# A change to a kernel

A Trainium2 kernel in raw Bass for eight cores. Each change is traced through the code before it is run; then its result is given, and at the end why.

## The inputs

From the reference program:

~~~python
D_MODEL = 1024
BATCH = 8
SEQ = 4096
DEPTH = 2
DEC_BATCH = 8
DEC_SEQ = 32
PAST_LEN = 4096
CHUNK = 64
N_EVEN = (DEPTH + 1) // 2
N_ODD = DEPTH // 2
POOL_GROUPS = 4
POOL_WINDOWS = (2, 4, 8, 16)
POOL_WIDTH = D_MODEL // 2
POOL_GROUP_DIM = POOL_WIDTH // POOL_GROUPS
POOL_HIST = max(POOL_WINDOWS) - 1
ATT_WIDTH = D_MODEL // 2
ATT_HEADS = 8
ATT_HEAD_DIM = ATT_WIDTH // ATT_HEADS
LEFT_CHUNKS = 8
BAND = LEFT_CHUNKS * CHUNK
REL_CLIP = 128
ML_WIDTH = D_MODEL
ML_HEADS = 4
ML_HEAD_DIM = ML_WIDTH // ML_HEADS
EVEN_IN = 2 * POOL_WIDTH + 4 * ATT_WIDTH
ODD_IN = 5 * ML_WIDTH + 2 * ML_HEADS
RMS_EPS = 1e-6
LN_EPS = 1e-6
def setup_inputs(seed: int = 0) -> dict:
    key = jax.random.key(seed)
    ks = jax.random.split(key, 20)
    nrm = jax.random.normal
    f32 = jnp.float32
    cache_rows = min(BAND, PAST_LEN)
    b_i = 0.1 * nrm(ks[16], (N_ODD, ML_HEADS), f32)
    b_f = jnp.linspace(3.0, 6.0, ML_HEADS, dtype=f32)[None, :] + 0.1 * nrm(ks[17], (N_ODD, ML_HEADS), f32)
    return {
        "x_prompt": nrm(ks[0], (BATCH, SEQ, D_MODEL), f32),
        "x_sample": nrm(ks[1], (DEC_BATCH, DEC_SEQ, D_MODEL), f32),
        "cache_pool": nrm(ks[2], (N_EVEN, DEC_BATCH, POOL_HIST, POOL_WIDTH), f32),
        "cache_k": nrm(ks[3], (N_EVEN, DEC_BATCH, cache_rows, ATT_HEADS, ATT_HEAD_DIM), f32),
        "cache_v": nrm(ks[4], (N_EVEN, DEC_BATCH, cache_rows, ATT_HEADS, ATT_HEAD_DIM), f32),
        "state_C": 0.05 * nrm(ks[5], (N_ODD, DEC_BATCH, ML_HEADS, ML_HEAD_DIM, ML_HEAD_DIM), f32),
        "state_n": 0.5 * jnp.abs(nrm(ks[6], (N_ODD, DEC_BATCH, ML_HEADS, ML_HEAD_DIM), f32)),
        "state_m": nrm(ks[7], (N_ODD, DEC_BATCH, ML_HEADS), f32),
        "norm_pre": 1.0 + 0.05 * nrm(ks[8], (DEPTH, D_MODEL), f32),
        "norm_post": 1.0 + 0.05 * nrm(ks[9], (DEPTH, D_MODEL), f32),
        "w_in_even": nrm(ks[10], (N_EVEN, D_MODEL, EVEN_IN), f32) * D_MODEL ** -0.5,
        "w_pool_mix": nrm(ks[11], (N_EVEN, POOL_GROUPS, POOL_GROUP_DIM, POOL_GROUP_DIM), f32) * POOL_GROUP_DIM ** -0.5,
        "pool_scale": 1.0 + 0.1 * nrm(ks[12], (N_EVEN, POOL_WIDTH), f32),
        "rel_bias": 0.5 * nrm(ks[13], (N_EVEN, ATT_HEADS, 2 * REL_CLIP + 1), f32),
        "w_out_even": nrm(ks[14], (N_EVEN, POOL_WIDTH + ATT_WIDTH, D_MODEL), f32) * (POOL_WIDTH + ATT_WIDTH) ** -0.5,
        "w_in_odd": nrm(ks[15], (N_ODD, D_MODEL, ODD_IN), f32) * D_MODEL ** -0.5,
        "b_gate_odd": jnp.concatenate([b_i, b_f], axis=-1),
        "mlstm_norm": 1.0 + 0.05 * nrm(ks[18], (N_ODD, ML_WIDTH), f32),
        "w_out_odd": nrm(ks[19], (N_ODD, ML_WIDTH, D_MODEL), f32) * ML_WIDTH ** -0.5,
    }
~~~

## The kernel

This version passes the check below. Parts that the changes do not touch are left out, as marked.

~~~python
import numpy as np
from contextlib import ExitStack
import concourse.bass as bass
import concourse.mybir as mybir
from concourse.bass_utils import run_bass_kernel_spmd
F32 = mybir.dt.float32
BF16 = mybir.dt.bfloat16
ALU = mybir.AluOpType
AF = mybir.ActivationFunctionType
AX = mybir.AxisListType
D = 1024
T = 4096
NS = 32
NMT = 8
# ... lines 15 to 17 left out
class Sig:
# ... lines 19 to 24 left out
        self.layer = 0
# ... lines 26 to 30 left out
    def tick(self, *key):
        self.n += self.by
        self.marks[self.flat(key)] = self.n
        return self.sem, self.by
    def at(self, *key):
        if "second" not in self.marks:
            return self.sem, 1
        return self.sem, self.marks[self.flat(key)]
    def in_layer(self, layer, *key):
        if "second" not in self.marks:
            return self.sem, 1
        return self.sem, self.marks[(layer,) + self.flat(key)[1:]]
    def now(self):
        return self.sem, self.n
# ... lines 45 to 48 left out
    def wait_ge(self, sem, value):
        if self.met.get(sem.name, 0) < value:
            self.met[sem.name] = value
            self.e.wait_ge(sem, value)
class Banks:
    def __init__(self, marks, ring, layer=0):
        self.marks = marks
        self.layer = layer
        self.size = ring
        self.area = {}
        self.before = {}
# ... lines 60 to 62 left out
        self.before[key] = [self.held[a] for a in areas if a in self.held]
# ... lines 64 to 77 left out
SIGNALS = (
    "pe_hT", "pe_bank", "pe_S", "pe_pv", "pe_attT", "pe_out", "pe_kT", "pe_ro", "pe_upd", "pe_outT",
    "a_sq", "a_h", "a_bank", "a_tanh", "a_exp", "a_e4", "a_post", "a_kT", "a_m", "a_C", "a_hc", "a_ctr",
    "v_const", "v_e4", "v_hT", "v_V", "v_gate", "v_pool", "v_mix", "v_PT", "v_nrm", "v_atk", "v_att", "v_y", "v_res",
    "v_m", "v_wv", "v_S", "v_st", "v_C", "v_out", "v_oT", "v_sg",
# ... lines 83 to 94 stand in the diff
def parts(m, j):
    return [p for p in GROUPS[j] if m or p[0] >= 0]
def groups_of(m):
    return [(hp, j) for hp in range(4) for j in range(5) if parts(m, j)]
def l0_order(banks):
    order = []
    later = []
    def step(*s):
        order.append(s)
# ... lines 104 to 114 left out
        kind = item[0]
# ... lines 116 to 121 left out
        if kind in ("gp", "ga"):
# ... lines 123 to 133 left out
        items = []
# ... lines 135 to 138 left out
        for kind in ("k", "q", "u", "ga", "gp"):
# ... lines 140 to 147 left out
    def spread_pool(m, items):
        at = min(2, len(items))
        items.insert(at, ("call", ("pool", m)))
        for g in range(4):
            at = min(at + (2 if g < 3 else 5), len(items))
            items.insert(at, ("call", ("pooled", m, g)) + ((("hist", m),) if g == 3 and m < NMT - 1 else ()))
    def sample_items():
        items = [("pool_p", NMT - 1, 0), ("s_hT",)] + [("s_feat", kind) for kind in ("q", "k", "u", "ga", "gp")]
        items.append(("call", ("s_cv",)))
# ... lines 157 to 162 stand in the diff
    def round_items(r):
        items = []
        new = in_proj(r + 1) if r + 1 < NMT else []
# ... lines 166 to 183 left out
        if r >= 1:
            first = items.index(("hT", g0 + 3)) + 1 if r + 1 < NMT else 6 if r < NMT else 0
# ... lines 186 to 192 stand in the diff
    for g in (0, 1):
        step("sq", g)
        step("h", g)
# ... lines 196 to 198 left out
    for r in range(-1, NMT):
        items = round_items(r)
# ... lines 201 to 225 left out
            pending.append((r, hp, j))
        while items:
# ... lines 228 to 233 stand in the diff
    step("s_pool")
    for g in range(4):
        step("s_pooled", g)
# ... lines 237 to 240 left out
    items = round_items(NMT)
    for hp in range(4):
# ... lines 243 to 246 left out
        if hp < 3:
            banks.fill(("S", "s", hp + 1, 0), "S")
            step("s_qk", hp + 1)
# ... lines 250 to 255 stand in the diff
    while later:
        passed()
# ... lines 258 to 279 left out
def l1_order(banks):
    order = []
# ... lines 282 to 290 left out
    def put(s):
        kind = s[0]
        if kind in ("hT", "kT", "outT", "ctr", "cin"):
            banks.ring(s)
        elif kind in DENSE and s not in banks.area:
            lead(s)
        elif kind in ("S", "gT"):
            banks.fill(s, "S")
        elif kind == "ro":
            banks.fill(s, "ro")
        elif kind == "upd":
            banks.fill(s, "S" if s[2] % 2 else "upd")
        order.append(s)
        if kind in DENSE:
            passed()
        if kind == "gate":
            for n, name in ((1, "g1"), (2, "g2"), (9, "gT"), (10, "g4")):
                after(n, (name, s[1]))
        elif kind == "k" and s[2] == 1:
            after(1, ("kT", s[1]))
        elif kind == "z":
            after(1, ("zg", s[1], s[2]))
        elif kind == "upd" and s[2] % 2 == 1:
            nxt = pos(s[1]) + 1
            if s[1] != "s" and nxt < len(CHUNKS) and tile_of(CHUNKS[nxt]) == tile_of(s[1]):
                after(1, ("cb", CHUNKS[nxt], s[2] // 2))
        elif kind == "g4" and s[1] != "s" and s[1]:
            for hh in range(4):
                after(1 + hh // 2, ("cb", 4 * s[1], hh))
        elif kind == "out":
            after(1, ("y",) + s[1:])
            if s[2] == 1:
                after(1, ("rms", s[1]))
                after(3, ("res", s[1]))
# ... lines 325 to 327 left out
    def load(n):
        return [("ld", CHUNKS[n])] if n < len(CHUNKS) else []
    def prep(n, what):
        return [(what, CHUNKS[n])] if n < len(CHUNKS) else []
# ... lines 332 to 334 left out
        items = [("k", c, 0), ("k", c, 1), ("o", c, 0)]
# ... lines 336 to 342 left out
    def steps(c, p, pp, items):
# ... lines 344 to 356 left out
        if p is not None:
# ... lines 358 to 371 left out
            out[rest[1]][0].append(("hc", p, 1))
            for k in range(4):
# ... lines 374 to 388 stand in the diff
        items = dense(c, pp)
        at = steps(c, p, pp, items)
        for s in items:
            lead(s)
            for x in at[s][0]:
                put(x)
            put(s)
            for x in at[s][1]:
# ... lines 397 to 404 stand in the diff
            put(("hT", 0))
            order.extend(prep(3, "h") + load(5) + prep(4, "sq"))
            put(("hT", 1))
# ... lines 408 to 446 left out
def build_nc(marks):
    nc = bass.Bass("TRN2", target_bir_lowering=False)
    def din(name, shape):
        return nc.dram_tensor(name, shape, F32, kind="ExternalInput").ap()
    def dout(name, shape):
        return nc.dram_tensor(name, shape, F32, kind="ExternalOutput").ap()
    xp = din("xp", [T, D])
# ... lines 454 to 460 left out
    gpre = din("gpre", [128, 2, 8])
    gpost = din("gpost", [128, 2, D])
# ... lines 463 to 470 left out
    ident = din("ident", [128, 128])
    w1in = din("w1in", [128, 8, 5128])
    w1out = din("w1out", [128, 8, D])
    bgate = din("bgate", [128, 8])
    gmlT = din("gmlT", [128, 8])
    tri = din("tri", [128, 128])
# ... lines 477 to 490 left out
    x1d = nc.dram_tensor("x1d", [T, D], F32, kind="Internal").ap()
    x1sd = nc.dram_tensor("x1sd", [NS, D], F32, kind="Internal").ap()
    with ExitStack() as st:
# ... lines 494 to 502 stand in the diff
            for s in S.values():
                marks[("fence", layer, s.name)] = s.n
                s.layer = layer + 1
        with ExitStack() as st0:
            def sb0(name, shape, dt=F32):
                return st0.enter_context(nc.sbuf_tensor(name, shape, dt))
            def ps0(name, shape, dt=F32):
# ... lines 510 to 525 stand in the diff
            mixedT = sb0("mixedT", [128, 12, 512], BF16)
            ex = sb0("ex", [128, 3, 2, 512], BF16)
            tg = sb0("tg", [128, 2, 512])
            rr = sb0("rr", [128, 512])
            rcp = sb0("rcp", [128, 4, 2])
            atk = sb0("atk", [128, 2, 512], BF16)
# ... lines 532 to 540 stand in the diff
            corr_t = sb0("corr_t", [128, 4, 16])
            twos = sb0("twos", [128, 64], BF16)
            nhalf = sb0("nhalf", [128, 1])
            nb = sb0("nb", [128, 8, 2])
            ms = sb0("ms", [128, 40])
            rs = sb0("rs", [128, 40])
# ... lines 547 to 552 stand in the diff
            uTs = tg[:, 0, 128:320].rearrange("p (g t) -> p g t", g=4)
            qTs = tg[:, 0, 320:384].bitcast(BF16).rearrange("p (g t) -> p g t", g=4)
# ... lines 555 to 573 left out
            gs_all = [(m, hp, j) for m in range(NMT) for hp, j in groups_of(m)]
            ex_slot = {k: n % 3 for n, k in enumerate(gs_all)}
            ex_prev = {k: gs_all[n - 3] if n >= 3 else None for n, k in enumerate(gs_all)}
            def bank(key):
# ... lines 578 to 583 stand in the diff
                if g == 3:
                    return tA[:].rearrange("p a f -> p (a f)")[:, 0:D]
                return xr[:, g % 2, :]
# ... lines 587 to 590 left out
            def pe0(e):
# ... lines 592 to 601 left out
                def feat(key, out, kind, c, rhs):
                    co = W0_COL[kind] + c * 128
# ... lines 604 to 606 left out
                def tok(key, kind, lhs, nt):
                    co = W0_COL[{"kt": "k", "ut": "u"}.get(kind, kind)]
# ... lines 609 to 750 left out
            def act0(e):
# ... lines 752 to 766 left out
                for s in order:
# ... lines 768 to 840 left out
                    elif kind == "kTc":
                        q.wait_ge(*S["pe_hT"].at(s))
                        src = bank(s).bitcast(BF16).rearrange("p (k t) -> p k t", k=8)[:, 0:4, :]
# ... lines 844 to 847 left out
                    elif kind == "s_feat":
                        src = bank(s)[:, 0:4 * NS].rearrange("p (c t) -> p c t", c=4)
# ... lines 850 to 880 left out
            def dve0(e):
# ... lines 882 to 889 left out
                def pooled(m, g, ut, n, first):
                    w = POOLW[g]
                    last = ut[:, g, :]
                    if g < 2:
                        base, lo, k, i = 16 - (w - 1), -(w - 1), 1, 0
                        while k < w:
# ... lines 896 to 901 left out
                            last, base, k, i = tA[:, i % 2, :], 0, 2 * k, i + 1
                        q.wait_ge(*S["v_pool"].now())
                    else:
                        q.wait_ge(*S["g_sum"].at(m, g))
                        last = tB[:, 0 if g == 2 else 1, :]
# ... lines 907 to 935 left out
                    e.tensor_tensor(out=mixedT[:, 4 + hp, 0:NS], in0=pN[:, 0:NS], in1=rrs, op=ALU.mult).then_inc(*S["v_att"].tick("s", hp))
# ... lines 937 to 945 left out
                e.tensor_copy(out=identb[:], in_=identf[:]).then_inc(*S["v_const"].tick("identb"))
# ... lines 947 to 949 left out
                    e.tensor_scalar(out=pscale_t[:], in0=pscale_t[:], scalar1=0.5, scalar2=None, op0=ALU.mult).then_inc(*S["v_const"].tick("pscale"))
# ... lines 951 to 955 left out
                def gate(s):
# ... lines 957 to 969 left out
                def hT_out(key, out, nt, *ev):
                    q.wait_ge(*S["pe_hT"].at(key))
                    src = bank(key).bitcast(BF16).rearrange("p (k t) -> p k t", k=8)[:, :, 0:nt]
# ... lines 973 to 975 left out
                for s in order:
# ... lines 977 to 1013 left out
                    elif kind == "qk":
# ... lines 1015 to 1026 left out
                        e.tensor_tensor(out=x, in0=x, in1=t, op=ALU.mult).then_inc(*S["v_PT"].tick(s[1:]))
                    elif kind == "norm":
                        norm(*s[1:])
                    elif kind == "attT":
# ... lines 1031 to 1033 left out
                            q.wait_ge(*S["pe_out"].at("out", 4 * m - 5, 1))
                        e.tensor_copy(out=mixedT[:, att_chunk(m, hp), :], in_=bank(s).bitcast(BF16)[:, 0:512]).then_inc(*S["v_att"].tick(m, hp))
                        B.emptied(s, S["v_att"], m, hp)
# ... lines 1037 to 1047 stand in the diff
                        y(s[1], s[2], 128 if s[1] != "s" else NS)
                    elif kind == "s_hT":
                        q.wait_ge(*S["v_gate"].now())
                        hT_out(s, hTs[:, :, :], NS, "s")
                    elif kind == "s_feat" and s[1] in ("gp", "ga"):
                        q.wait_ge(*S["a_tanh"].at(s))
                        q.wait_ge(*S["v_nrm"].at("rg", NMT - 2, 3))
                        src = bank(s)[:, 0:4 * NS].rearrange("p (c t) -> p c t", c=4)
                        e.scalar_tensor_tensor(out=gpTs if s[1] == "gp" else gaTs, in0=tgs[:, 0 if s[1] == "gp" else 1, :, :], scalar=1.0, in1=src,
                                               op0=ALU.add, op1=ALU.mult).then_inc(*S["v_gate"].tick(s))
                        B.emptied(s, S["v_gate"], *s)
                    elif kind == "s_tok" and s[1] == "V":
                        q.wait_ge(*S["pe_bank"].at(s))
# ... lines 1061 to 1065 left out
                    elif kind == "s_mix":
                        q.wait_ge(*S["pe_bank"].at(s))
                        q.wait_ge(*S["v_gate"].at("s_feat", "gp"))
                        q.wait_ge(*S["pe_out"].at("out", 4 * NMT - 5, 1))
# ... lines 1070 to 1082 left out
                        e.tensor_tensor(out=x, in0=x, in1=ES[0:NS, h0:h0 + 2, 4, :], op=ALU.mult).then_inc(*S["v_PT"].tick("s", hp))
# ... lines 1084 to 1087 left out
            def pool0(e):
                q = Seq(e)
                def sums(m, g, ut, n):
# ... lines 1091 to 1094 left out
                    last = ut[:, g, :]
# ... lines 1096 to 1100 left out
                    while k < w:
# ... lines 1102 to 1107 left out
                        last, base, k, i = tB[:, i % 2, :], 0, 2 * k, i + 1
# ... lines 1109 to 1127 left out
                for kind in ("V", "k", "q", "u", "ga", "gp"):
                    co = W0_COL[kind]
# ... lines 1130 to 1135 left out
                e.dma_start(out=wmixb[:], in_=wmix).then_inc(*S["d_wmix"].tick(0))
                for s in order:
# ... lines 1138 to 1151 left out
                    elif s[0] == "s_x":
                        q.wait_ge(*S["a_h"].at(4 * NMT - 1))
                        e.dma_start(out=ckb, in_=ck.rearrange("(b p) f -> p b f", p=128)).then_inc(*S["d_ck"].tick(0))
                        rstd("s", NS, 32)
                    elif s[0] == "s_cv":
                        q.wait_ge(*S["pe_pv"].at(NMT - 2, 3, 4))
                        for blk in range(4):
# ... lines 1159 to 1168 stand in the diff
                        sums("s", 3, uTs, NS)
                    elif s[0] == "rms":
                        post("s", NS, 0)
                fence(q, 0)
            def sp0(e):
                q = Seq(e)
                for s in order:
                    kind = s[0]
                    if kind == "ld":
# ... lines 1178 to 1180 left out
                        e.dma_start(out=rows(g), in_=xp[g * 128:(g + 1) * 128, :]).then_inc(*rows_sig(g).tick(g))
                        if g == 0:
                            e.dma_start(out=identf[:], in_=ident).then_inc(*S["d_ident"].tick(0))
                            e.dma_start(out=gpre_t[:], in_=gpre).then_inc(*S["d_gpre"].tick(0))
                    if kind == "V" and s[1] == 0 and s[2] == 0:
                        for dst, src in ((pscale_t[:], pscale), (corr_t[:], corr), (gpost_t[:], gpost[:, 0, :])):
                            e.dma_start(out=dst, in_=src).then_inc(*S["d_const"].tick("all"))
                        e.dma_start(out=nb[:], in_=biasT[:, :, 2, 0:2]).then_inc(*S["d_small"].tick(0))
                        e.dma_start(out=maskf, in_=mask5[:, 0:5:4, :]).then_inc(*S["d_mask"].tick(0))
                        q.wait_ge(*S["d_wV"].at(0))
                        for p in range(2):
                            e.dma_start(out=biasf[:, 4 * p:4 * p + 4, :, :], in_=biasT[:, 4 * p:4 * p + 4, 0:2, :]).then_inc(*S["d_bias"].tick(p))
                    elif kind == "V" and s[1] == NMT - 1:
                        j = s[2]
                        q.wait_ge(*S["a_bank"].at(s))
                        e.dma_start(out=o_v_p[j * 128:(j + 1) * 128, :], in_=ostg[:, 0, :]).then_inc(*S["d_o0"].tick("v", j))
                    elif kind == "kt":
                        j = s[2]
                        q.wait_ge(*S["a_bank"].at(s))
                        e.dma_start(out=o_k_p[j * 128:(j + 1) * 128, :], in_=ostg[:, 1, :]).then_inc(*S["d_o1"].tick("k", j))
                    elif kind == "pool_p":
                        q.wait_ge(*S["a_bank"].at(s))
# ... lines 1203 to 1220 stand in the diff
                        q.wait_ge(*S["pe_bank"].at("pool_p", NMT - 1, 0))
                        e.dma_start(out=tA[0:15, 0, 0:512], in_=cpool).then_inc(*S["d_bias"].tick("cpool"))
                        e.dma_start(out=biasS_sb, in_=biasS.rearrange("p h d q -> p (h d q)")).then_inc(*S["d_bias"].tick("s"))
                    elif kind == "s_tok":
                        which = s[1]
                        q.wait_ge(*S["a_bank"].at(s))
                        if which == "ut":
                            e.dma_start(out=o_pool_s, in_=ostg[17:32, 0, :]).then_inc(*S["d_o0"].tick("pool_s"))
                        elif which == "kt":
                            e.dma_start(out=o_k_s, in_=ostg[0:NS, 1, :]).then_inc(*S["d_o1"].tick("k_s"))
                        else:
                            e.dma_start(out=o_v_s, in_=ostg[0:NS, 0, :]).then_inc(*S["d_o0"].tick("v_s"))
                    elif kind == "res":
                        q.wait_ge(*S["v_res"].at("s"))
                        e.dma_start(out=x1sd, in_=xr[0:NS, 0, :]).then_inc(*S["d_x1s"].tick("out"))
# ... lines 1236 to 1243 left out
        with ExitStack() as st1:
            def sb1(name, shape, dt=F32):
# ... lines 1246 to 1256 stand in the diff
            ktok = sb1("ktok", [128, 3, D], BF16)
            kT = sb1("kT1", [128, 2, 8, 128], BF16)
# ... lines 1259 to 1266 left out
            outm = sb1("outm", [128, D], BF16)
            outT = sb1("outT", [128, 8, 128], BF16)
            xq = sb1("xq1", [128, 2, D])
# ... lines 1270 to 1279 stand in the diff
            mall = sb1("mall", [4, 2, 5])
            Mt = sb1("Mt", [4, 4])
# ... lines 1282 to 1285 left out
            bgc = sb1("bgc", [36, 1])
# ... lines 1287 to 1308 left out
            def sl2(c):
                return pos(c) % 2
# ... lines 1311 to 1318 left out
            def par(r):
                return 1 if r == "s" else r % 2
            def pe1(e):
# ... lines 1322 to 1331 left out
                def project(s, half):
                    kind = s[0]
                    if half == 0:
# ... lines 1335 to 1344 stand in the diff
                            out, lhs, rhs = ring(s)[:, 0:n], W1["q"][:, kc, s[2] * 128:(s[2] + 1) * 128], hT[:, kc, 0:n]
                        elif kind == "gate":
                            n = 4 * 128 if s[1] != "s" else NS
                            out, lhs, rhs = ring(s)[0:36, 0:n], Wg[:, kc, :], hT[:, kc, 0:n]
                        else:
                            nt = rows_of(s[1])
                            t0 = in_tile(s[1]) * 128
                            lhs = outT[:, kc, 0:nt] if kind == "out" else hT[:, kc, t0:t0 + nt]
                            out, rhs = ring(s)[0:nt, :], W1[kind][:, kc, s[2] * 512:(s[2] + 1) * 512]
# ... lines 1354 to 1360 stand in the diff
                        project(s[1], 0)
                    elif kind in ("q", "gate", "k", "v", "o", "z", "out"):
# ... lines 1363 to 1371 left out
                    elif kind == "gT":
# ... lines 1373 to 1382 left out
                        e.matmul(out=pS[:, 32:32 + nj], lhsT=ones4[:, :], rhs=ddg[:].rearrange("p j h -> p (j h)")[:, 0:nj], start=True,
                                 stop=True).then_inc(*S["pe_S"].tick(s))
# ... lines 1385 to 1423 left out
                    elif kind == "cin":
# ... lines 1425 to 1434 left out
                        i.then_inc(*S["pe_bank"].tick(s))
                    elif kind == "ctr":
# ... lines 1437 to 1446 left out
                        i.then_inc(*S["pe_bank"].tick(s))
                fence(q, 1)
            def act1(e):
                q = Seq(e)
                def from_bank(key, out, src, scale=1.0):
                    q.wait_ge(*S["pe_bank"].at(key))
                    e.activation(out=out, in_=src, func=AF.Copy, scale=scale).then_inc(*S["a_bank"].tick(key))
                    B1.emptied(key, S["a_bank"], *key)
                for s in order1:
                    kind = s[0]
# ... lines 1457 to 1463 stand in the diff
                                     accum_out=ms[0:nt, pos(c):pos(c) + 1]).then_inc(*S["a_sq"].tick("l1", c))
                    elif kind == "h":
# ... lines 1466 to 1468 left out
                        if back(c, 2) is not None:
                            q.wait_ge(*S["pe_hT"].at("hT", back(c, 2)))
                        e.activation(out=h[0:nt, sl2(c), :], in_=xr[0:nt, sl2(c), :], func=AF.Copy, scale=rs[0:nt, pos(c):pos(c) + 1]).then_inc(*S["a_h"].tick("l1", c))
# ... lines 1472 to 1543 left out
                    elif kind == "out":
                        c, hf = s[1:]
                        nt = rows_of(c)
                        q.wait_ge(*S["pe_bank"].at(s))
                        q.wait_ge(*S["a_sq"].now())
                        q.wait_ge(*S["a_post"].now())
                        e.activation(out=junk[0:nt, 0:512], in_=ring(s)[0:nt, :], func=AF.Square, scale=1.0 / 32.0,
                                     accum_out=pms[0:nt, sl2(c), hf:hf + 1]).then_inc(*S["a_post"].tick("l1", c, hf))
                    elif kind == "ctr":
                        which, n = s[1:]
                        q.wait_ge(*S["pe_bank"].at(s))
# ... lines 1555 to 1563 left out
            def dve1(e):
                q = Seq(e)
# ... lines 1566 to 1578 stand in the diff
                        t0 = in_tile(c) * 128
                        q.wait_ge(*S["pe_hT"].at(s))
                        scaled_T(s, S["v_hT"], hT[:, :, t0:t0 + nt], nt, gpre_t[:, 1, :], "l1", c)
                    elif kind == "g1":
                        r = s[1]
                        n = 512 if r != "s" else NS
                        q.wait_ge(*S["pe_bank"].at("gate", r))
                        if tile_before(r) is not None:
                            q.wait_ge(*S["pe_S"].at("gT", tile_before(r)))
                        e.tensor_scalar(out=AC[:, 0, 0:n], in0=ring(("gate", r))[32:36, 0:n], scalar1=bgc[32:36, :], scalar2=None,
                                        op0=ALU.add).then_inc(*S["v_m"].tick("ig", r))
# ... lines 1590 to 1717 left out
                    elif kind == "outT":
# ... lines 1719 to 1722 left out
                        if back(c, 1) is not None:
                            q.wait_ge(*S["pe_bank"].at("out", back(c, 1), 1))
# ... lines 1725 to 1734 left out
                    elif kind == "res":
# ... lines 1736 to 1740 left out
                        q.wait_ge(*S["d_xq%d" % sl2(c)].at("l1", c))
                        e.scalar_tensor_tensor(out=x, in0=ysb[0:nt, :], scalar=prs[0:nt, sl2(c), 1:2], in1=x, op0=ALU.mult,
                                               op1=ALU.add).then_inc(*S["v_res"].tick("l1", c))
                    elif kind == "y":
                        c, hf = s[1:]
# ... lines 1746 to 1751 stand in the diff
                                        op=ALU.mult).then_inc(*S["v_y"].tick("l1", c, hf))
                        B1.emptied(key, S["v_y"], "l1", c, hf)
                    elif kind == "cin":
                        n = s[1]
                        q.wait_ge(*S["pe_bank"].at(s))
# ... lines 1757 to 1762 left out
            def pool1(e):
# ... lines 1764 to 1768 left out
                e.dma_start(out=Wg[:, :, 0:4], in_=w1in[:, :, 5124:5128]).then_inc(*S["d_w1g"].tick(0))
                e.dma_start(out=Wg[:, :, 32:36], in_=w1in[:, :, 5120:5124]).then_inc(*S["d_w1g"].tick(1))
                e.memset(mall[:, 0, 0:1], 0.0).then_inc(*S["g_set"].tick("m"))
                for s in order1:
# ... lines 1773 to 1788 left out
                    elif kind == "rms":
# ... lines 1790 to 1794 left out
                        e.tensor_tensor(out=a, in0=pms[0:nt, sl2(c), 0:1], in1=pms[0:nt, sl2(c), 1:2], op=ALU.add).then_inc(*S["g_prs"].tick("sum1", c))
                        q.wait_ge(*S["g_prs"].now())
                        e.tensor_scalar(out=a, in0=a, scalar1=EPS, scalar2=None, op0=ALU.add).then_inc(*S["g_prs"].tick("eps1", c))
                        q.wait_ge(*S["g_prs"].now())
# ... lines 1799 to 1811 stand in the diff
                fence(q, 1)
            def sp1(e):
                q = Seq(e)
                for s in order1:
                    kind = s[0]
                    if kind == "ld":
# ... lines 1818 to 1837 stand in the diff
                        if back(c, 2) is not None:
# ... lines 1839 to 1844 stand in the diff
                        c = s[1]
                        nt = rows_of(c)
                        q.wait_ge(*S["v_res"].at("l1", c))
                        dst = ys if c == "s" else yp[c * 128:(c + 1) * 128, :]
                        e.dma_start(out=dst, in_=xq[0:nt, sl2(c), :]).then_inc(*S["d_y%d" % sl2(c)].tick("l1", c))
                    elif kind == "ctr":
# ... lines 1851 to 1856 left out
                        else:
                            e.dma_start(out=on.rearrange("h (c k) -> (h c) k", c=2), in_=ctr[0:8, 0, 0:128]).then_inc(*S["d_ctr0"].tick(which, n))
                            m_at = mall[:, 1, 1:2] if which == "s" else mall[:, (NMT - 1) % 2, 4:5]
                            q.wait_ge(*S["v_m"].at("m", "s" if which == "s" else NMT - 1))
# ... lines 1861 to 1895 left out
def kernel(x_prompt, x_sample, cache_pool, cache_k, cache_v, state_C, state_n, state_m,
# ... lines 1897 to 1906 left out
    tri = np.triu(np.ones((128, 128), np.float32))
# ... lines 1908 to 1941 left out
~~~

## The check

Each version is built for the chip and then run in the instruction-level simulator with its race detector on. The run must end, and the outputs must be finite and agree with the reference within bounds. A version can fail by a data race, a semaphore race, a deadlock, NaN or inf, wrong values, a read of memory that it has not written, or a refusal by the build. The simulator fills memory that was never written with NaN and refuses most reads of bytes that still belong to an earlier tile. The race detector takes semaphore waits and drains, with what follows from them, as order. Queue order serves between TensorE's matmuls and transposes, except in the row-tile case below; on another engine it does not order a compute instruction's write after an earlier compute instruction's read, whatever the distance. It also counts as data races, when nothing orders them, two engines on one PSUM bank and 32-partition quadrant, reads included; two matmuls from different row tiles of one tiling mode into one bank and quadrant; and two Pool instructions in which different Q7 cores both read or both write the same 16 partitions, the cores being counted from each operand's start partition. A wait on an engine's compute instruction covers its earlier compute instructions. Most reads of SBUF or PSUM bytes last written under another tensor's name are refused, padding included.

## Change 1, to the kernel above

~~~diff
--- before.py
+++ after.py
@@ -83,12 +83,13 @@
     "g_set", "g_rs", "g_sum", "g_u", "g_res", "g_prs", "g_ln", "g_zero",
 )
 LOADS = (
-    "d_ident", "d_gpre", "d_const", "d_x0", "d_x1", "d_xq0", "d_xq1", "d_y0", "d_y1", "d_o0", "d_o1", "d_bias", "d_mask", "d_small", "d_wmix",
+    "d_ident", "d_gpre", "d_const", "d_x0", "d_x1", "d_xq0", "d_xq1", "d_xq2", "d_xq3", "d_y0", "d_y1", "d_y2", "d_y3", "d_o0", "d_o1", "d_bias", "d_mask", "d_small", "d_wmix",
     "d_wV", "d_wk", "d_wu", "d_wq", "d_wgp", "d_wga", "d_wout", "d_ck", "d_cv", "d_x1s",
     "d_c1", "d_x10", "d_x11", "d_ctr0", "d_ctr1", "d_n", "d_w1g", "d_w1k", "d_w1o", "d_w1z", "d_w1v", "d_w1q", "d_w1out",
 )
 W0_COL = {"u": 0, "q": 512, "k": 1024, "V": 1536, "gp": 2048, "ga": 2560}
 EARLY_W1 = ("k", "o", "z")
+LATE_W1 = ("q", "v", "out")
 W1_COL = {"q": 0, "k": 1024, "v": 2048, "o": 3072, "z": 4096}
 GROUPS = (((0, 0, 4),), ((-1, 0, 4),), ((-2, 0, 3), (3, 3, 4)), ((-3, 0, 2), (2, 2, 4)), ((-4, 0, 1), (1, 1, 4)))
 TABLED = ((0, 2, 1), None, (2, 4, 0), (1, 4, 0), (0, 3, 0))
@@ -157,6 +158,7 @@
         items += [("s_tok", kind) for kind in ("ut", "kt", "V")]
         items.append(("call", ("early_w1",)))
         items += [("kTc", blk) for blk in range(4)]
+        items.append(("call", ("x1_0",)))
         spread_pool(NMT - 1, items)
         items.insert(items.index(("call", ("pooled", NMT - 1, 3))) + 1, ("call", ("s_ld",)))
         return items
@@ -186,7 +188,12 @@
             last = items.index(("mix", r, 0)) if r < NMT else 0
             for j in range(3, -1, -1):
                 g = 4 * (r - 1) + j
-                items[first + (last - first) * j // 4:first + (last - first) * j // 4] = [("call", ("xq", g)), ("out", g, 0), ("out", g, 1)]
+                loads = (("xq", g),)
+                if r == NMT - 1:
+                    loads = tuple(("xq", x) for x in range(g, g + 4)) if j == 0 else (("xq", g + 1),) if j == 3 else ()
+                elif r == NMT:
+                    loads = tuple(("xq", x) for x in range(g + 1, g + 4)) if j == 0 else ()
+                items[first + (last - first) * j // 4:first + (last - first) * j // 4] = [("call",) + loads, ("out", g, 0), ("out", g, 1)]
         return items
     for g in range(4):
         step("ld", g)
@@ -228,6 +235,7 @@
             take()
     while pending:
         pv(banks, order, later, *pending.pop(0))
+    step("late_w1", "q")
     step("s_es")
     banks.ring(("s_cpool",))
     step("s_cpool")
@@ -250,6 +258,7 @@
         if hp == 1:
             banks.ring(("s_mix",))
             step("s_mix")
+    step("late_w1", "v")
     for hf in range(2):
         banks.ring(("out", "s", hf))
         order.append(("out", "s", hf))
@@ -374,15 +383,10 @@
                 i, h = spots[k * len(spots) // 4]
                 out[i][h].append(("upd", p, 4 + k))
         return out
-    for n in (0, 1):
-        order.extend(load(n))
-    for n in (0, 1):
-        order.extend(prep(n, "sq") + prep(n, "h"))
-    order.extend(load(2))
+    order.extend(prep(0, "sq") + prep(0, "h") + load(2))
     order.append(("in_s",))
-    for i in range(5):
-        put(("cin", i))
     put(("hT", "s"))
+    order.extend(prep(1, "sq") + prep(1, "h"))
     prev = [None, None]
     for c in CHUNKS:
         p, pp = prev
@@ -397,8 +401,12 @@
                 put(x)
             if c == "s" and s == ("k", c, 0):
                 order.extend(prep(2, "sq") + prep(2, "h") + load(3) + load(4))
+                order.append(("consts",))
             if c == "s" and s == ("o", c, 0):
                 order.extend(prep(3, "sq"))
+            if c == "s" and s == ("z", c, 1):
+                for i in range(5):
+                    put(("cin", i))
         if c == "s":
             for hh in range(4):
                 order.append(("cb", "s", hh))
@@ -494,9 +502,16 @@
         S = {n: Sig(nc, st, n, marks) for n in SIGNALS}
         S.update({n: Sig(nc, st, n, marks, 16) for n in LOADS})
         WA = st.enter_context(nc.sbuf_tensor("WA", [128, 24576], BF16))
+        WB = st.enter_context(nc.sbuf_tensor("WB", [128, 24672], BF16))
+        xr = st.enter_context(nc.sbuf_tensor("xr", [128, 2, D], F32))
+        identf = st.enter_context(nc.sbuf_tensor("identf", [128, 128], F32))
+        identb = st.enter_context(nc.sbuf_tensor("identb", [128, 128], BF16))
+        gpre_t = st.enter_context(nc.sbuf_tensor("gpre_t", [128, 2, 8], F32))
+        W1 = {kind: WA[:, n * 8192:(n + 1) * 8192].rearrange("p (k f) -> p k f", k=8) for n, kind in enumerate(EARLY_W1)}
+        W1.update({kind: WB[:, n * 8192:(n + 1) * 8192].rearrange("p (k f) -> p k f", k=8) for n, kind in enumerate(LATE_W1)})
         def fence(q, layer):
             for s in S.values():
-                if layer == 0 and s.name in ["d_w1" + kind for kind in EARLY_W1]:
+                if layer == 0 and s.name in ["d_x1s"] + ["d_w1" + kind for kind in EARLY_W1 + LATE_W1]:
                     continue
                 q.wait_ge(s.sem, marks.get(("fence", layer, s.name), 0))
         def close(layer):
@@ -510,16 +525,15 @@
                 return st0.enter_context(nc.psum_tensor(name, shape, dt))
             W0 = WA[:].rearrange("p (k f) -> p k f", k=8)
             W0out = sb0("W0out", [128, 8, D], BF16)
-            E4 = sb0("E4", [128, 8, 4, 128], BF16)
-            kR = sb0("kR", [128, 4, 12, 128], BF16)
-            Vr = sb0("Vr", [128, 12, 8, 65], BF16)
-            qT = sb0("qT", [128, 2, 4, 512], BF16)
-            xr = sb0("xr", [128, 2, D])
+            E4 = WB[:, 0:4096].rearrange("p (h d q) -> p h d q", h=8, d=4)
+            qT = WB[:, 4096:8192].rearrange("p (m c t) -> p m c t", m=2, c=4)
+            kR = WB[:, 8192:14336].rearrange("p (c b t) -> p c b t", c=4, b=12)
+            Vr = WB[:, 14336:20576].rearrange("p (b h d) -> p b h d", b=12, h=8)
+            gaK = WB[:, 20576:24672].rearrange("p (m c t) -> p m c t", m=2, c=4)
             h = sb0("h", [128, 2, D], BF16)
             hT = sb0("hT", [128, 8, 512], BF16)
             uT = sb0("uT", [128, 4, 528])
             gpT = sb0("gpT", [128, 4, 512], BF16)
-            gaK = sb0("gaK", [128, 2, 4, 512], BF16)
             pooledT = sb0("pooledT", [128, 4, 512], BF16)
             tA = sb0("tA", [128, 2, 528])
             tB = sb0("tB", [128, 2, 528])
@@ -532,9 +546,6 @@
             ysb = sb0("ysb", [128, D])
             xq = sb0("xq", [128, 2, D])
             junk = sb0("junk", [128, D], BF16)
-            identf = sb0("identf", [128, 128])
-            identb = sb0("identb", [128, 128], BF16)
-            gpre_t = sb0("gpre_t", [128, 2, 8])
             gpost_t = sb0("gpost_t", [128, D])
             wmixb = sb0("wmixb", [128, 4, 128], BF16)
             pscale_t = sb0("pscale_t", [128, 4])
@@ -547,6 +558,7 @@
             pms = sb0("pms", [128, 2, 2])
             prs = sb0("prs", [128, 2, 2])
             ostg = sb0("ostg", [128, 2, 512])
+            xqx = hT[:].rearrange("p k t -> p (k t)").bitcast(F32).rearrange("p (a f) -> p a f", a=2)
             biasf = xq[:].rearrange("p a (h d q) -> p (a h) d q", d=2, q=128)
             maskf = ysb[:, 0:256].rearrange("p (d q) -> p d q", d=2)
             hTs = tg[:, 0, 0:128].bitcast(BF16).rearrange("p (k t) -> p k t", k=8)
@@ -578,6 +590,10 @@
                 return pD[:, B.area[key][0], :]
             def att_chunk(m, hp):
                 return 4 + 4 * (m % 2) + hp
+            def res_at(g):
+                return g % 2 if g < 4 * NMT - 8 else g % 4
+            def res_rows(g):
+                return xq[:, res_at(g), :] if res_at(g) < 2 else xqx[:, res_at(g) - 2, :]
             def rows(g):
                 if g == 2:
                     return ostg[:].rearrange("p a f -> p (a f)")
@@ -1037,11 +1053,11 @@
                     elif kind == "res":
                         g = s[1]
                         nt, par = (128, g % 2) if g != "s" else (NS, 0)
-                        x = xq[:, par, :] if g != "s" else xr[0:NS, 0, :]
+                        x = res_rows(g) if g != "s" else xr[0:NS, 0, :]
                         q.wait_ge(*S["g_prs"].at(g))
                         q.wait_ge(*S["v_y"].at(g, 1))
                         if g != "s":
-                            q.wait_ge(*S["d_xq%d" % par].at(g))
+                            q.wait_ge(*S["d_xq%d" % res_at(g)].at(g))
                         e.scalar_tensor_tensor(out=x, in0=ysb[0:nt, :], scalar=prs[0:nt, par, 1:2], in1=x, op0=ALU.mult,
                                                op1=ALU.add).then_inc(*S["v_res"].tick(g))
                     elif kind == "y":
@@ -1159,10 +1175,18 @@
                             e.dma_start(out=Vr[:, 8 + blk, :, 0:64], in_=cv[blk * 128:(blk + 1) * 128, :].rearrange("p (h d) -> p h d", d=64)).then_inc(*S["d_cv"].tick(0))
                     elif s[0] == "early_w1":
                         q.wait_ge(*S["pe_bank"].at("s_tok", "V"))
-                        for n, kind in enumerate(EARLY_W1):
-                            co = W1_COL[kind]
-                            e.dma_start(out=WA[:, n * 8192:(n + 1) * 8192].rearrange("p (k f) -> p k f", k=8),
-                                        in_=w1in[:, :, co:co + 1024]).then_inc(*S["d_w1" + kind].tick(0))
+                        for kind in EARLY_W1:
+                            e.dma_start(out=W1[kind], in_=w1in[:, :, W1_COL[kind]:W1_COL[kind] + D]).then_inc(*S["d_w1" + kind].tick(0))
+                    elif s == ("late_w1", "q"):
+                        q.wait_ge(*S["pe_S"].at(gs_all[-1]))
+                        q.wait_ge(*S["v_PT"].at(gs_all[-1]))
+                        e.dma_start(out=W1["q"], in_=w1in[:, :, W1_COL["q"]:W1_COL["q"] + D]).then_inc(*S["d_w1q"].tick(0))
+                    elif s == ("late_w1", "v"):
+                        q.wait_ge(*S["pe_pv"].at("s", 3))
+                        q.wait_ge(*S["v_att"].at("s", 3))
+                        q.wait_ge(*S["v_mix"].at("s"))
+                        e.dma_start(out=W1["v"], in_=w1in[:, :, W1_COL["v"]:W1_COL["v"] + D]).then_inc(*S["d_w1v"].tick(0))
+                        e.dma_start(out=W1["out"], in_=w1out).then_inc(*S["d_w1out"].tick(0))
                     elif s[0] == "s_pool":
                         sums("s", 2, uTs, NS)
                     elif s == ("s_pooled", 2):
@@ -1203,18 +1227,24 @@
                         e.dma_start(out=o_pool_p, in_=ostg[0:15, 0, :]).then_inc(*S["d_o0"].tick("pool_p"))
                     elif kind == "xq":
                         g = s[1]
-                        if g >= 2:
-                            q.wait_ge(*S["d_y%d" % (g % 2)].at(g - 2))
+                        if g < 2:
+                            q.wait_ge(*S["a_e4"].at(7))
+                        elif g in (4 * NMT - 6, 4 * NMT - 5):
+                            q.wait_ge(*S["pe_bank"].at("gp", NMT - 1, 3))
                         else:
-                            q.wait_ge(*S["a_e4"].at(7))
-                        e.dma_start(out=xq[:, g % 2, :], in_=xp[g * 128:(g + 1) * 128, :]).then_inc(*S["d_xq%d" % (g % 2)].tick(g))
+                            q.wait_ge(*S["d_y%d" % res_at(g)].at(g - 2 if g < 4 * NMT - 4 else g - 4))
+                        e.dma_start(out=res_rows(g), in_=xp[g * 128:(g + 1) * 128, :]).then_inc(*S["d_xq%d" % res_at(g)].tick(g))
                     elif kind == "res" and s[1] != "s":
                         g = s[1]
                         q.wait_ge(*S["v_res"].at(g))
-                        e.dma_start(out=x1d[g * 128:(g + 1) * 128, :], in_=xq[:, g % 2, :]).then_inc(*S["d_y%d" % (g % 2)].tick(g))
+                        e.dma_start(out=x1d[g * 128:(g + 1) * 128, :], in_=res_rows(g)).then_inc(*S["d_y%d" % res_at(g)].tick(g))
                     elif kind == "s_x":
                         q.wait_ge(*S["a_h"].at(4 * NMT - 2))
                         e.dma_start(out=xr[0:NS, 0, :], in_=xs).then_inc(*S["d_x0"].tick("s"))
+                    elif kind == "x1_0":
+                        q.wait_ge(*S["pe_hT"].at("kTc", 3))
+                        q.wait_ge(*S["d_y0"].at(0))
+                        e.dma_start(out=xr[:, 1, :], in_=x1d[0:128, :]).then_inc(*S["d_x11"].tick(0))
                     elif kind == "s_ld":
                         q.wait_ge(*S["v_pool"].at(NMT - 1, 3))
                         q.wait_ge(*S["g_sum"].at(NMT - 1, 3))
@@ -1246,11 +1276,7 @@
                 return st1.enter_context(nc.sbuf_tensor(name, shape, dt))
             def ps1(name, shape, dt=F32):
                 return st1.enter_context(nc.psum_tensor(name, shape, dt))
-            W1 = {kind: WA[:, n * 8192:(n + 1) * 8192].rearrange("p (k f) -> p k f", k=8) for n, kind in enumerate(EARLY_W1)}
-            W1late = sb1("W1late", [128, 3, 8, D], BF16)
-            W1.update({kind: W1late[:, n, :, :] for n, kind in enumerate(("q", "v", "out"))})
             Wg = sb1("Wg", [128, 8, 36], BF16)
-            xr = sb1("xr1", [128, 2, D])
             h = sb1("h1", [128, 2, D], BF16)
             hT = sb1("hT1", [128, 8, 512], BF16)
             qT = sb1("qT1", [128, 8, 512], BF16)
@@ -1270,10 +1296,7 @@
             ysb = sb1("ysb1", [128, D])
             junk = sb1("junk1", [128, D], BF16)
             gpost_t = sb1("gpost1_t", [128, D])
-            identf = sb1("identf1", [128, 128])
-            identb = sb1("identb1", [128, 128], BF16)
             tri_t = sb1("tri_t", [128, 128])
-            gpre_t = sb1("gpre1_t", [128, 2, 8])
             gml_t = sb1("gml_t", [128, 8])
             AC = sb1("AC", [4, 2, 512])
             Bt = sb1("Bt", [4, 512])
@@ -1335,10 +1358,10 @@
                         need_free(s)
                         if kind == "out":
                             q.wait_ge(*S["v_oT"].at(s[1]))
-                            q.wait_ge(*S["d_w1out"].at(0))
+                            q.wait_ge(*S["d_w1out"].in_layer(0, 0))
                         else:
                             q.wait_ge(*S["v_hT"].at("l1", tile_chunks(s[1])[-1] if kind in ("q", "gate") else s[1]))
-                            q.wait_ge(*(S["d_w1g"].at(1) if kind == "gate" else S["d_w1" + kind].in_layer(0, 0) if kind in EARLY_W1 else S["d_w1" + kind].at(0)))
+                            q.wait_ge(*(S["d_w1g"].at(1) if kind == "gate" else S["d_w1" + kind].in_layer(0, 0)))
                     for kc in range(4 * half, 4 * half + 4):
                         if kind == "q":
                             n = 4 * 128 if s[1] != "s" else NS
@@ -1354,7 +1377,6 @@
                         i = e.matmul(out=out, lhsT=lhs, rhs=rhs, start=kc == 0, stop=kc == 7)
                     if half == 1:
                         i.then_inc(*S["pe_bank"].tick(s))
-                q.wait_ge(*S["v_const"].at("identb1"))
                 for s in order1:
                     kind = s[0]
                     if kind == "lead":
@@ -1457,7 +1479,8 @@
                     if kind == "sq":
                         c = s[1]
                         nt = rows_of(c)
-                        q.wait_ge(*S["d_x1%d" % sl2(c)].at(c))
+                        if c not in ("s", 0):
+                            q.wait_ge(*S["d_x1%d" % sl2(c)].at(c))
                         q.wait_ge(*S["a_sq"].now())
                         q.wait_ge(*S["a_post"].now())
                         e.activation(out=junk[0:nt, :], in_=xr[0:nt, sl2(c), :], func=AF.Square, scale=1.0 / 32.0,
@@ -1566,13 +1589,12 @@
                 def scaled_T(key, sig, out, nt, gain, *ev):
                     e.tensor_tensor(out=out, in0=ring8(key, nt), in1=gain.unsqueeze(2).to_broadcast([128, 8, nt]), op=ALU.mult).then_inc(*sig.tick(*ev))
                     B1.emptied(key, sig, *ev)
-                q.wait_ge(*S["d_c1"].at("ident"))
-                e.tensor_copy(out=identb[:], in_=identf[:]).then_inc(*S["v_const"].tick("identb1"))
-                q.wait_ge(*S["d_c1"].at("consts"))
-                e.tensor_scalar(out=bgc[0:4, :], in0=bgc[0:4, :], scalar1=-1.0, scalar2=None, op0=ALU.mult).then_inc(*S["v_const"].tick("nbf"))
-                e.tensor_scalar(out=gml_t[:], in0=gml_t[:], scalar1=0.25, scalar2=None, op0=ALU.mult).then_inc(*S["v_const"].tick("gml"))
                 for s in order1:
                     kind = s[0]
+                    if kind == "consts":
+                        q.wait_ge(*S["d_c1"].at("consts"))
+                        e.tensor_scalar(out=bgc[0:4, :], in0=bgc[0:4, :], scalar1=-1.0, scalar2=None, op0=ALU.mult).then_inc(*S["v_const"].tick("nbf"))
+                        e.tensor_scalar(out=gml_t[:], in0=gml_t[:], scalar1=0.25, scalar2=None, op0=ALU.mult).then_inc(*S["v_const"].tick("gml"))
                     if kind == "hT":
                         c = s[1]
                         nt = rows_of(c)
@@ -1746,6 +1768,7 @@
                         nt = rows_of(c)
                         key = ("out", c, hf)
                         q.wait_ge(*S["a_post"].at("l1", c, hf))
+                        q.wait_ge(*S["d_const"].at("gpost"))
                         if back(c, 1) is not None:
                             q.wait_ge(*S["v_res"].at("l1", back(c, 1)))
                         e.tensor_tensor(out=ysb[0:nt, hf * 512:(hf + 1) * 512], in0=ring(key)[0:nt, :], in1=gpost_t[0:nt, hf * 512:(hf + 1) * 512],
@@ -1799,13 +1822,6 @@
                         if back(c, 2) is not None:
                             q.wait_ge(*S["v_res"].at("l1", back(c, 2)))
                         e.tensor_tensor(out=b, in0=a, in1=nhalf[0:nt, :], op=ALU.pow).then_inc(*S["g_prs"].tick("l1", c))
-                    elif kind == "in_s":
-                        q.wait_ge(*S["d_ctr0"].at("in"))
-                        q.wait_ge(*S["d_x10"].at("s"))
-                        q.wait_ge(*S["d_x11"].at(0))
-                        for kind in ("q", "v"):
-                            e.dma_start(out=W1[kind], in_=w1in[:, :, W1_COL[kind]:W1_COL[kind] + D]).then_inc(*S["d_w1" + kind].tick(0))
-                        e.dma_start(out=W1["out"], in_=w1out).then_inc(*S["d_w1out"].tick(0))
                     elif kind == "zero":
                         q.wait_ge(*S["pe_bank"].at("ctr", "s", 4))
                         e.memset(Cf[:], 0.0).then_inc(*S["g_zero"].tick(0))
@@ -1818,20 +1834,18 @@
                         c = s[1]
                         if back(c, 2) is not None:
                             q.wait_ge(*S["a_h"].at("l1", back(c, 2)))
-                        src, nt = (x1sd, NS) if c == "s" else (x1d[c * 128:(c + 1) * 128, :], 128)
-                        e.dma_start(out=xr[0:nt, sl2(c), :], in_=src).then_inc(*S["d_x1%d" % sl2(c)].tick(c))
-                        if c == 0:
-                            e.dma_start(out=identf[:], in_=ident).then_inc(*S["d_c1"].tick("ident"))
-                            q.wait_ge(*S["d_c1"].now())
-                            for n, (dst, src) in enumerate(((gpre_t[:], gpre), (gpost_t[:], gpost[:, 1, :]), (tri_t[:], tri), (gml_t[:], gmlT),
-                                                            (bgc[0:4, :], bgate[0:1, 4:8].rearrange("a k -> k a")),
-                                                            (bgc[32:36, :], bgate[0:1, 0:4].rearrange("a k -> k a")))):
-                                e.dma_start(out=dst, in_=src).then_inc(*S["d_c1"].tick("consts"))
+                        if c == 1:
+                            q.wait_ge(*S["d_x1s"].in_layer(0, "out"))
+                        e.dma_start(out=xr[:, sl2(c), :], in_=x1d[c * 128:(c + 1) * 128, :]).then_inc(*S["d_x1%d" % sl2(c)].tick(c))
                     elif kind == "in_s":
+                        for dst, src in ((bgc[0:4, :], bgate[0:1, 4:8].rearrange("a k -> k a")), (bgc[32:36, :], bgate[0:1, 0:4].rearrange("a k -> k a")),
+                                         (gml_t[:], gmlT), (tri_t[:], tri)):
+                            e.dma_start(out=dst, in_=src).then_inc(*S["d_c1"].tick("consts"))
                         for hh in range(4):
                             e.dma_start(out=sCf[:, 2 * hh:2 * hh + 2, :], in_=sC[hh].rearrange("(vb p) k -> p vb k", p=128)).then_inc(*S["d_ctr0"].tick("in"))
                         e.dma_start(out=snf, in_=sn.rearrange("h (c k) -> (h c) k", c=2)).then_inc(*S["d_ctr0"].tick("in"))
                         e.dma_start(out=mall[:, 1, 0:1], in_=sm).then_inc(*S["d_n"].tick("sm"))
+                        e.dma_start(out=gpost_t[:], in_=gpost[:, 1, :]).then_inc(*S["d_const"].tick("gpost"))
                     elif kind == "xq":
                         c = s[1]
                         nt = rows_of(c)
@@ -1839,6 +1853,8 @@
                             q.wait_ge(*S["d_y%d" % sl2(c)].at("l1", back(c, 2)))
                         else:
                             q.wait_ge(*S["pe_bank"].at("cin", 4))
+                        if c == "s":
+                            q.wait_ge(*S["d_x1s"].in_layer(0, "out"))
                         src = x1sd if c == "s" else x1d[c * 128:(c + 1) * 128, :]
                         e.dma_start(out=xq[0:nt, sl2(c), :], in_=src).then_inc(*S["d_xq%d" % sl2(c)].tick("l1", c))
                     elif kind == "res":
~~~

### Trace

1. Hunks in diff order.
   - `LOADS` gains d_xq2, d_xq3, d_y2, d_y3. `LATE_W1` is new.
   - `sample_items` gains call `x1_0` after the kTc items.
   - `round_items` moves the xq loads of rounds 7 and 8.
   - Steps `late_w1` q and v are added.
   - `l1_order`: no loads for chunks "s" and 0, cin moved after z of "s", step `consts` added.
   - WB, xr, identf, identb, gpre_t move to the outer stack. W1 views sit on WA and WB, and `fence` skips d_x1s and the d_w1 of `EARLY_W1` and `LATE_W1`.
   - E4, qT, kR, Vr, gaK become views of WB. xqx becomes a view of hT.
   - `res_at` and `res_rows` are new, and res on DVE and SP uses them.
   - Pool issues the late weights in layer 0. SP gets new xq waits and `x1_0`.
   - Layer 1: PE weight waits, ACT sq waits, DVE consts, a gpost wait, the Pool in_s block removed, SP ld, in_s and xq changed.

2. WB sizes, in bf16 elements. E4 is 8·4·128 = 4096, ending at 4096. qT is 2·4·512 = 4096, ending at 8192. kR is 4·12·128 = 6144, ending at 14336. Vr is 12·8·65 = 6240, ending at 20576. gaK is 4096, ending at 24672. The slices agree with the declared width. Layer 0 only changes where these bytes live. Layer 1 drops W1late (49152 bytes) for WB (49344), a growth of 192 bytes; the total cannot be formed from the printed lines.

3. Does the late q load destroy live data? W1["q"] is WB[0:8192], which is E4 and qT. `gs_all[-1]` is (7, 3, 4), whose TABLED entry is (0, 3, 0), so it has a v_PT tick through `tick(s[1:])`. Pool waits for `pe_S.at(gs_all[-1])` and `v_PT.at(gs_all[-1])`. PE runs in program order, so qT reads are over, and the DVE wait covers earlier E4 reads. The sample uses qTs, a view of tg. ES is defined in left-out lines, so its home is not settled here. Its fifth index along axis 2 does not fit E4's four, so it is not E4 itself; a reshaped view cannot be excluded.

4. The late v and out loads. W1["v"] is 8192..16384: kR and the first 2048 elements of Vr. W1["out"] is 16384..24576: the rest of Vr and most of gaK. Pool waits for `pe_pv.at("s", 3)`, `v_att.at("s", 3)` and `v_mix.at("s")`. The first follows every S and pv matmul on PE. The second closes the gate reads that feed `mixedT[:, 4 + hp, 0:NS]`. Earlier writers of kR and Vr, s_cv among them, are ordered through the PE reads. The bytes stay under the name WB, and layer 1's PE waits on `in_layer(0, 0)` for each weight, so skipping these semaphores in the fence leaves no unguarded reader. The casting DMA is on Pool, as the Trainium skill's DMA page requires of casts.

5. Residual slots by hand.
   - g = 22 and 23: slots 0 and 1.
   - g = 24: slot 0, waits d_y0 at 22. g = 25: slot 1, waits d_y1 at 23.
   - g = 26 and 27: slots 2 and 3 in hT, wait pe_bank ("gp", 7, 3).
   - g = 28: slot 0, waits d_y0 at 24. 29, 30, 31 wait d_y1 at 25, d_y2 at 26, d_y3 at 27.
   
   Every wait names a key ticked on that semaphore. hT holds 8192 bytes, exactly two rows of 1024 fp32. DVE uses `d_xq%d % res_at(g)` and SP stores from `res_rows(g)`, so both sides agree.

6. Is hT still read when xq 26 lands? gp is the last kind of in_proj, but `pool_p` of round 7 comes after it and may read hT; its PE lines are left out. The load call is inserted at `first` = 6, and pool_p is item 0. SP itself waits `a_bank.at(s)` for pool_p before it reaches xq 26, so that matmul has finished either way. The kt branch on SP waits the same way. s_hT and s_feat use hTs in tg.

7. Could another left-out view sit in hT? biasS_sb is loaded in s_ld after v_pool, g_sum and pe_bank of pool_p. The g_sum wait points at memory that Pool's sums touch, such as uT or tB, since the cpool target tA belongs to DVE. The definition is not printed, so this remains a residual risk.

8. Can SP wait on its own later work? xq 28 goes before out 27 in round 7 and needs the res 24 store; out 24 stands at the j = 0 place, about three quarters of the span earlier. xq 29 to 31 open round 8 and need res 25 to 27; after out 27, round 7 still has the last quarter of its span and the mix items. That is ample beside the short `after` delays visible in layer 1; layer 0's own delays are left out. Calls with no loads become `("call",)`, and the handler is left out.

9. x1_0 writes xr[:, 1, :]. The load of ckb waits `a_h.at(4 * NMT - 1)`, which suits a view of that half, and `pe_hT.at("kTc", 3)` follows its last transpose. h of g = 31 is earlier by the same chain. x1d rows 0..127 are complete through `d_y0.at(0)`. In layer 1, chunk 0 has pos 1 and slot 1, and the fence includes d_x11, so dropping the ACT wait is covered. Chunk "s" in slot 0 was written by DVE under the same name xr, and v_res is fenced.

10. The d_x1s store may still be reading xr[0:32, 0, :] in layer 1. The next writer is load(2), chunk 1, which waits a_h of "s" and then `d_x1s.in_layer(0, "out")`. The only reader of x1sd is xq "s", with the same wait. Both places close.

11. Constants. gpre_t was loaded whole in layer 0, identb was written by DVE, and both are fenced, so the removed PE wait on identb1 loses nothing. `consts` follows the first dense item, ("k", "s", 0), while g1 comes one step after gate. Four DMAs share d_c1, but the wait is for the full 64. DVE's y waits `d_const.at("gpost")`; that tick follows layer 0's total. hT of "s" runs before consts and needs only gpre_t.

12. cin now follows ("z", "s", 1). Its first printed follower is `("cb", "s", hh)`, appended after the loop, and ro belongs to the next chunk. The first xq loads wait `pe_bank.at("cin", 4)`. Removing Pool's in_s takes only waits that guarded its own weight DMAs.

13. Weighing. No printed line gives a race, a cycle or an unwritten read. The riskiest access is xq 26 and 27 over hT, closed by the gp wait together with SP's earlier wait on pool_p. What remains is the unseen homes of ES and biasS_sb; were one in hT or E4, a data race would come first. The forecast is a pass.

Verdict before the run: it passes the check (chance of passing: 75 in 100).

### Result

The version deadlocked.

~~~text
DeadlockException: Deadlock detected!
simulate(): machine quiescent with 5 timeline(s) still parked — deadlock:
  Core 0: PE waits for DVE, DVE waits for PE.
  Core 0: PE is stuck at I-9373 (EventSemaphore, just before kernel.py:1453): s_v_gate (Sem126) is 67 and must be >= 68. DVE I-17382 (TensorScalarPtr, kernel.py:1684) would add 1, but comes 5 instructions after I-17377, where DVE is stuck; 64 more instructions would add to it.
  Core 0: DVE is stuck at I-17377 (EventSemaphore, just before kernel.py:1781): s_pe_bank (Sem101) is 249 and must be >= 250. PE I-9377 (Matmult, kernel.py:1453) would add 1, but comes 4 instructions after I-9373, where PE is stuck; 415 more instructions would add to it.
  Core 0: PL is stuck at I-20518 (EventSemaphore, just before kernel.py:1802): s_a_sq (Sem110) is 37 and must be >= 38. ACT I-15558 (Activation, kernel.py:1486) would add 1, but comes 27 instructions after I-15531, where ACT is stuck; 28 more instructions would add to it.
  Core 0: ACT is stuck at I-15531 (EventSemaphore, just before kernel.py:1475): s_pe_bank (Sem101) is 249 and must be >= 252. PE I-9377 (Matmult, kernel.py:1453) would add 1, but comes 4 instructions after I-9373, where PE is stuck; 415 more instructions would add to it.
  Core 0: SP is stuck at I-21140 (EventSemaphore, just before kernel.py:1839): s_a_h (Sem111) is 36 and must be >= 37. ACT I-15555 (Activation, kernel.py:1494) would add 1, but comes 24 instructions after I-15531, where ACT is stuck; 29 more instructions would add to it.
~~~

## Trying a fix

PE needs `v_gate` 68, which DVE adds five instructions beyond its own wait for `pe_bank` 250; PE adds 250 four instructions beyond its stop. DVE is likely in `cin`, PE before a `cin` transpose into the ring bank of ("z", "s", 1). `put` queues that bank's reader with `after(1, ("zg", ...))`, so it is emitted only once the next dense step has passed. Change 1 puts five `cin` steps directly after that z, ahead of `zg`. DVE must finish them first, while a `cin` needs the bank `zg` frees. ACT's 252 is likely the next projection; Pool's `a_sq` 38 and SP's `a_h` 37 follow ACT. One repair is to emit `zg` first. Testing the order for it keeps the late placement without guessing which projection follows.

~~~diff
--- before.py
+++ after.py
@@ -405,5 +405,5 @@
             if c == "s" and s == ("o", c, 0):
                 order.extend(prep(3, "sq"))
-            if c == "s" and s == ("z", c, 1):
+            if c == "s" and ("zg", "s", 1) in order and ("cin", 0) not in order:
                 for i in range(5):
                     put(("cin", i))
~~~

The five `cin` steps now follow `zg` of ("s", 1), so DVE frees that bank before it waits for them. The extra projection in the ring is likely emptied by ACT in its own step, since ACT stands in `from_bank` at 252. `cin` must still precede `cb`, which needs a dense step of "s" after z; ACT's distance to the next h supports one. A pending `g1` or `g2`, or a race hidden behind the deadlock, is the remaining risk. A pass is more likely than not. Chance of passing: 66 in 100.

The patched version passed the check.

The run confirms that `cin` after `zg` ends the cycle and, since the outputs agree, that `cin` still precedes its readers; that version was not run on a chip. Which projection follows z was a guess at left-out lines. DVE's place in `cin` need not be one: counted from the hunk headers, kernel.py:1781 lies in DVE's `cin` branch and kernel.py:1453 in PE's. The bodies of both branches and of `zg` are left out, so the link from `v_gate` 68 to `zg` rests on the printed `after(1, ...)` and on the patched run. The patch cures the fault and keeps the late placement, giving up one dense step of earliness. No other hunk was tested alone.

## Why change 1 failed

The rule comes from the code and the message: a ring reuse must not wait for an emptying step that its own in-order engine reaches only after a wait for that reuse. Here DVE empties the bank in `zg` and must first get through `cin`, which waits for PE's reuse. In the kernel before the change, `cin` stood in the preamble, before any z held a bank. These are real semaphore waits on in-order engines, so a chip would hang too; not run.

The trace in hindsight. Step 12 went wrong. It says "cin now follows ("z", "s", 1)" and then checks only what comes after: `cb`, `ro` and the xq wait on `("cin", 4)`. It never asks which step empties the banks that the five ring fills take. Its "first printed follower" also overlooks `zg` of ("s", 1), which the printed `put` has queued at that point.

Step 8 even notes "the short `after` delays visible in layer 1" but uses them only to excuse layer 0. Step 13's "No printed line gives a race, a cycle or an unwritten read" falls with step 12, and its ranking puts a data race first where a hang came. Step 12's "`ro` belongs to the next chunk" was also stated without a printed line.

The counts in steps 2 and 5 hold on recounting. The worry over `ES` and `biasS_sb` in steps 3 and 7 was not a fault the checker met: the patched version keeps those lines.

To carry over. When a change moves steps that take a rotating PSUM bank, list which step empties each bank still held at the new place, deferred steps included, and check that the engine of that step does not first wait, directly or through another engine, for the reuse. Putting the emptying step before the reuse in the shared order is a plain way to keep this.
